# A change to a kernel

A Trainium2 kernel in raw Bass. Each change is traced through the code before it is run; then its result is given, and at the end why.

## The inputs

From the reference program:

~~~python
D_MODEL = 1024
BATCH = 1
SEQ = 256
DEPTH = 2
CHUNK = 64
Q_BLOCK = 128
D_SSM = 512
SSM_GROUP = 16
N_GROUPS = D_SSM // SSM_GROUP
STATE = 64
N_HEADS = 8
HEAD_DIM = 64
D_ATTN = N_HEADS * HEAD_DIM
IDX_HEADS = 8
IDX_DIM = 32
TOPK_MAX = 256
IDX_SCALE = (IDX_HEADS ** -0.5) * (IDX_DIM ** -0.5)
ATTN_SCALE = HEAD_DIM ** -0.5
N_BUCKETS = 32
MAX_DIST = 128
D_FF = 2816
N_BRANCH = 2
IN_SIZES = (D_SSM, D_ATTN, D_ATTN, D_ATTN, IDX_HEADS * IDX_DIM, IDX_DIM, IDX_HEADS, D_MODEL, D_MODEL)
D_IN = sum(IN_SIZES)
ALPHA = (2 * DEPTH) ** 0.25
BETA = (8 * DEPTH) ** -0.25
LN_EPS = 1e-5
kernel_name = "hybrid_s5_dsa_macaron_deepnorm"
_drawn_inputs = setup_inputs
def setup_inputs(seed: int = 0) -> dict:
    key = jax.random.key(seed)
    ks = jax.random.split(key, 24)
    nrm = lambda k, shape, scale: jax.random.normal(k, shape, jnp.float32) * scale
    L_ = DEPTH
    lam_im0 = jnp.pi * jnp.arange(STATE, dtype=jnp.float32)
    return {
        "x": nrm(ks[0], (BATCH, SEQ, D_MODEL), 1.0),
        "ffn1_w_up": nrm(ks[1], (L_, D_MODEL, 2 * D_FF), D_MODEL ** -0.5),
        "ffn1_w_down": nrm(ks[2], (L_, D_FF, D_MODEL), BETA * D_FF ** -0.5),
        "ln1_g": 1.0 + nrm(ks[3], (L_, D_MODEL), 0.02),
        "ln1_b": nrm(ks[4], (L_, D_MODEL), 0.02),
        "w_in": nrm(ks[5], (L_, D_MODEL, D_IN), D_MODEL ** -0.5),
        "ssm_lam_re": -0.5 + nrm(ks[6], (L_, N_GROUPS, STATE), 0.01),
        "ssm_lam_im": lam_im0 + nrm(ks[7], (L_, N_GROUPS, STATE), 0.01),
        "ssm_log_dt": jax.random.uniform(ks[8], (L_, N_GROUPS), jnp.float32,
                                         math.log(1e-3), math.log(1e-1)),
        "ssm_b_re": nrm(ks[9], (L_, N_GROUPS, STATE, SSM_GROUP), (2 * SSM_GROUP) ** -0.5),
        "ssm_b_im": nrm(ks[10], (L_, N_GROUPS, STATE, SSM_GROUP), (2 * SSM_GROUP) ** -0.5),
        "ssm_c_re": nrm(ks[11], (L_, N_GROUPS, SSM_GROUP, STATE), STATE ** -0.5),
        "ssm_c_im": nrm(ks[12], (L_, N_GROUPS, SSM_GROUP, STATE), STATE ** -0.5),
        "ssm_d": nrm(ks[13], (L_, D_SSM), 1.0),
        "ssm_w_glu": nrm(ks[14], (L_, D_SSM, D_SSM), D_SSM ** -0.5),
        "w_branch": nrm(ks[15], (L_, N_BRANCH, D_SSM, D_MODEL), BETA * D_SSM ** -0.5),
        "w_out": nrm(ks[16], (L_, D_MODEL, D_MODEL), BETA * D_MODEL ** -0.5),
        "ln2_g": 1.0 + nrm(ks[17], (L_, D_MODEL), 0.02),
        "ln2_b": nrm(ks[18], (L_, D_MODEL), 0.02),
        "ffn2_w_up": nrm(ks[19], (L_, D_MODEL, 2 * D_FF), D_MODEL ** -0.5),
        "ffn2_w_down": nrm(ks[20], (L_, D_FF, D_MODEL), BETA * D_FF ** -0.5),
        "ln3_g": 1.0 + nrm(ks[21], (L_, D_MODEL), 0.02),
        "ln3_b": nrm(ks[22], (L_, D_MODEL), 0.02),
        "rel_bias": nrm(ks[23], (N_BUCKETS, N_HEADS), 0.5),
    }
def setup_inputs(seed=0):
    import zlib
    import numpy as np
    out = dict(_drawn_inputs(seed))
    spreads = {}
    factors = {'ssm_lam_re': 64.0,
     'ssm_lam_im': 64.0,
     'ssm_log_dt': 64.0,
     'ssm_b_re': 64.0,
     'ssm_b_im': 64.0,
     'ssm_c_re': 64.0,
     'ssm_c_im': 64.0,
     'ssm_w_glu': 3.725,
     'rel_bias': 4.518}
    for name, (base, spread) in spreads.items():
        noise = np.random.default_rng([zlib.crc32(name.encode()), seed]).standard_normal(out[name].shape)
        drawn = base * np.exp(spread * noise) if base else spread * noise
        out[name] = __import__('jax').numpy.asarray(drawn.astype(out[name].dtype))
    for name, factor in factors.items():
        out[name] = (out[name] * factor).astype(out[name].dtype)
    return out
~~~

## The kernel

This version passes the check below. Parts that the changes do not touch are left out, as marked.

~~~python
import math
from contextlib import ExitStack
import concourse.bass as bass
from concourse import mybir
F32 = mybir.dt.float32
F32R = mybir.dt.float32r
BF16 = mybir.dt.bfloat16
ALU = mybir.AluOpType
ACT = mybir.ActivationFunctionType
P = 128
SEQ = 256
D = 1024
# ... lines 13 to 15 left out
D_SSM = 512
SSM_GROUP = 16
N_GROUPS = D_SSM // SSM_GROUP
STATE = 64
N_HEADS = 8
# ... lines 21 to 37 left out
NJ = N_GROUPS // 2
NQ = D_SSM // P
# ... lines 40 to 45 left out
PROJ = [("u", 0, 512), ("idx", 2048, 296), ("q", 512, 512), ("k", 1024, 512), ("v", 1536, 512),
        ("gs", 2344, 512), ("gs", 2856, 512), ("ga", 3368, 512), ("ga", 3880, 512)]
NPROJ = len(PROJ)
PROJ_Q = 4 * NPROJ
BRANCH_Q = D_ATTN // P
GLU_Q = D_SSM // P // 2
OUT_Q = KT
MIX_Q = PROJ_Q + 2 * BRANCH_Q + GLU_Q + OUT_Q
MIX0 = FFN_Q
FFN2_0 = MIX0 + MIX_Q
LAYER_Q = FFN2_0 + FFN_Q
GLU0 = MIX0 + PROJ_Q
BRA0 = GLU0 + GLU_Q
BRS0 = BRA0 + BRANCH_Q
OUT0 = BRS0 + BRANCH_Q
PEEL = 3
LOOP_I = (NC_UP - PEEL) // 2
OLD_C = 2
TURN_H = {0: 0, 2: 1}
PAIR_IN = [(2, 0, 0), (2, 0, 3)]
TURN_AT = [(1, 1, 1), (2, 0, 1)]
TURNED = {2: 0, 3: 6}
IDX_AT = [(2, 1, 1), (2, 1, 3), (3, 0, 2)]
OUT_AT = [(5, 1, 1), (6, 0, 1), (7, 1, 1), (8, 0, 1)]
# ... lines 70 to 76 stand in the diff
END_K = 5
END_PIECES = [(0, 512), (512, 1024)]
START = 1
COMBOS = N_HEADS * NT
N_PAIRS = N_HEADS // 2
IDX_BATCH = [(0, range(0, 8)), (1, range(0, 4)), (1, range(4, 8))]
KEYS = [P, SEQ]
NEG_FILL = -1e30
TAKEN = -3e38
INV_2PI = 1.0 / (2 * math.pi)
MAGIC = 1.5 * 2 ** 23
TWO_PI_PARTS = [6.28125, 0.0019340515136718750, 1.2556659146e-06]
def build(nc, A, out):
    sem = nc.alloc_semaphore
    def sb(name, shape, dt=F32):
        return nc.alloc_sbuf_tensor(name, shape, dt)
    raw = sb("raw", [P, RAW, QW])
    ring_at = (nc.sbuf_base + 31) // 32 * 32
    whi = sb("whi", [P, RING, QW], F32R)
    wlo = sb("wlo", [P, RING, QW], F32R)
    x = sb("x", [P, NT, D])
    x_hl = sb("x_hl", [P, KT, 2, SEQ], F32R)
    xh, xl = x_hl[:, :, 0, :], x_hl[:, :, 1, :]
    tab_at = (nc.sbuf_base + 31) // 32 * 32
    tab_c = sb("tab_c", [P, NJ, HALF])
    tab_s = sb("tab_s", [P, NJ, HALF])
    y_hl = nc.alloc_sbuf_tensor_at("y_hl", [P, 2, NQ, SEQ], F32R, offset=tab_at)
    ys_hl = nc.alloc_sbuf_tensor_at("ys_hl", [P, 2, NQ, SEQ], F32R, offset=tab_at + 4 * NJ * HALF)
    y_h, y_l, ys_h, ys_l = y_hl[:, 0], y_hl[:, 1], ys_hl[:, 0], ys_hl[:, 1]
    b_t = sb("b_t", [P, NQ, 4, P])
    c_t = sb("c_t", [P, 4, NJ, 32])
    k0_t = sb("k0_t", [P, NQ, P])
# ... lines 109 to 118 left out
    small = sb("small", [P, 24, NJ])
    d_col = sb("d_col", [P, NQ])
# ... lines 121 to 145 left out
    b_raw = place("b_raw", [P, 2, NJ, 32])
    at_t = place("at_t", [P, 2, NQ, P])
    tmp = place("tmp", [P, P])
    params = place("params", [P, 3, NJ])
# ... lines 150 to 155 left out
    u_t = place("u_t", [P, NQ, SEQ])
# ... lines 157 to 182 left out
    glu = place("glu", [P, NQ, SEQ])
    ps = nc.alloc_psum_tensor("ps", [P, 8, 512], F32)
    bias_rows = nc.dram_tensor("bias_rows", (N_HEADS, 512), F32, kind="Internal").ap()
    a_rows = nc.dram_tensor("a_rows", (2 * NJ, P), F32, kind="Internal").ap()
# ... lines 187 to 190 left out
    S = {}
    for name in ("first_landed first_hi first_lo hi_done split_done pe_used rest_done ident_landed const_landed affine_landed const_ready tok_ready "
                 "xt_done xh_done x_ready up_done silu_done h_ready ht_done hh_done h_split acc_done "
                 "var_ready rstd_ready dve_chain pool_chain out_done bias_built bias_stored "
                 "tab_ready gate_low up_low gate_sum gate_silu up_sum up_h par_landed b_landed c_landed d_landed lam_ready "
                 "angle_ready sincos_ready a_ready at_done at_read a_stored a_landed bc_landed bt_ready ct_ready cg_ready k0_done k0_ready ca_ready "
                 "proj_done proj_read pt_done pt_read bu_done bu_read decay_ready scan_done states_ready y_used "
                 "idx_done relu_done weighted idx_added mask_ready mask_set s_done neg_max_ready exp_done prt_done prt_read "
                 "pv_done inv_ready prob_ready yah_done ya_split bra_read y_sum gelu_done yh_done y_split gm_done "
                 "tanh_done glu_ready ysh_done ys_split brs_done bra_done merged_ready mt_done mh_done m_split").split():
        S[name] = sem(name)
# ... lines 202 to 204 left out
    BU, PV, TB, YB = 2, 3, 5, 6
    TP = [5, 3]
    PT = 6
    def tok(i):
        return slice(i * P, (i + 1) * P)
# ... lines 210 to 230 left out
    def by_tokens(f, c):
        return OLD_C * f + c
    def by_features(f, c):
        return (NC_UP - OLD_C) * f + c - OLD_C
    def halves(b, g):
        banks = slice(UP_BANKS[b][g], UP_BANKS[b][g] + 2)
# ... lines 237 to 267 left out
    with block:
        @block.sync
        def _(sp):
            def load(passed, s, pairs):
                if s >= RAW:
                    sp.wait_ge(S["split_done"], used(s - RAW + 1) + passed)
                for dst, src in pairs:
                    sp.dma_start(dst, src).then_inc(raw_landed[s % RAW], 16)
# ... lines 276 to 283 left out
            def load_affine(l, dst, names):
                for j, name in enumerate(names):
                    sp.dma_start(dst[:, j, :], A[name][bass.ds(l, 1), :].partition_broadcast(P)
# ... lines 287 to 324 left out
            for l in range(DEPTH):
# ... lines 326 to 329 left out
                for c, (_, col, w) in enumerate(PROJ):
                    for q in range(4):
                        s = tile(l, c) + q
                        load(0, s, [(rows(s, w)[:, kk, :], w_in[l, :, 2 * q + kk, col:col + w])
# ... lines 334 to 344 left out
                sp.wait_ge(S["ya_split"], N_PAIRS * (l + 1))
                load_affine(l, affine_mix, ("ln2_g", "ln2_b"))
                ffn(l, 2, 3 * l + 2, mix(l, FFN2_0))
            for half in range(2):
                cols = slice(512 * half, 512 * half + 512)
# ... lines 350 to 356 left out
        def _(act):
# ... lines 358 to 371 left out
            def h_hi(f, c):
                act.wait_ge(S["ht_done"], by_tokens(f, c) + 1)
# ... lines 374 to 387 left out
            def feature_chunk(i, f, s, c, b):
# ... lines 389 to 397 left out
                nc.scalar.copy(hh[:, bass.ds(2 * c, 2), :], halves(b, 1)[0]).then_inc(S["hh_done"], 1)
# ... lines 399 to 402 left out
            def store_a(l):
                act.wait_ge(S["at_done"], l + 1)
                nc.scalar.copy(tmp[0:2 * NJ, :], ps[0:2 * NJ, 1, 0:P]).then_inc(S["at_read"], 1)
                act.wait_ge(S["at_read"], l + 1)
                act.dma_start(a_rows, tmp[0:2 * NJ, :]).then_inc(S["a_stored"], 16)
# ... lines 408 to 414 left out
            def ffn(f, s0, prep):
                for c in range(OLD_C):
# ... lines 417 to 419 left out
                h_hi(f, OLD_C - 1)
                for c in range(OLD_C, PEEL):
# ... lines 422 to 425 left out
                for k in range(HK - RING):
                    splits(s0 + UP_Q + RING + k, 1)
                    if prep is not None and k == TURN_A_AT:
                        store_a(prep)
            def proj_read(l, c, t):
                wait_proj(act, l, c, t)
                name, col, w = PROJ[c]
                src = ps[:, proj_bank(c, t), :]
                ins = None
                if name == "u":
                    ins = nc.scalar.copy(stg[:, c % 2, t, :], src)
                elif name == "idx":
                    nh = IDX_HEADS * IDX_DIM
                    nc.scalar.copy(stg[:, c % 2, t, 0:nh], src[:, 0:nh])
                    nc.scalar.copy(stg[:, c % 2, t, nh:nh + P].rearrange("p (r n) -> p r n", r=4),
                                   src[:, nh:nh + IDX_DIM].unsqueeze(1).to_broadcast([P, 4, IDX_DIM]))
                    ins = nc.scalar.mul(wi[:, t, :], src[:, nh + IDX_DIM:w], IDX_SCALE)
                elif name == "v":
                    ins = nc.scalar.copy(v_sb[:, t, :], src)
                else:
                    b, half = (0 if name == "gs" else 1), (c - 5) % 2
                    if half == 0:
                        act.wait_ge(S["states_ready"], NQ * l + 2 * b + t + 1)
                    ins = nc.scalar.activation(gates[:, t, b, half * 512:half * 512 + 512], src, ACT.Tanh,
                                               scale=0.5)
                ins.then_inc(S["proj_read"], 1)
            def turned_read(l, c):
                for b in range(2):
                    wait_proj(act, l, c, b)
                    src = ps[:, TURNED[c] + b, :].rearrange("p (m n) -> p m n", m=2)
                    if PROJ[c][0] == "q":
                        ins = nc.scalar.mul(q_t[:, 2 * b:2 * b + 2, :], src, ATTN_SCALE)
                    else:
                        ins = nc.scalar.copy(k_t[:, 2 * b:2 * b + 2, :], src)
                    ins.then_inc(S["proj_read"], 1)
            def pt_read(l, c):
                for t in range(NT):
                    act.wait_ge(S["pt_done"], 4 * l + 2 * c + t + 1)
                    src = ps[:, PT + t, :].rearrange("p (k n) -> p k n", k=4)
                    if c == 1:
                        nc.scalar.copy(qi_t[:, :, tok(t)], src[:, 0:2, :])
                        ins = nc.scalar.copy(ki_t[:, tok(t)], src[:, 2, :])
                    else:
                        ins = nc.scalar.copy(u_t[:, :, tok(t)], src)
                    ins.then_inc(S["pt_read"], 1)
            def bu_copy(l, half):
                act.wait_ge(S["bu_done"], 2 * l + half + 1)
                for q in (2 * half, 2 * half + 1):
                    at = (q % 2) * SEQ
                    src = ps[:, BU:BU + 4, at:at + SEQ].rearrange("p r (v n) -> p v r n", v=2)
                    nc.scalar.copy(turned_in(q), src).then_inc(S["bu_read"], 1)
# ... lines 477 to 489 left out
            def load_bias(l, hd):
                src = bass.AP(bias_rows.tensor, hd * 512 + 1, [[1, P], [1, 3 * P]])
# ... lines 492 to 496 left out
                act.dma_start(bias_g[:, hd % 2, :], src).then_inc(g_landed[hd % 2], 16)
            def exp_probs(l, p):
# ... lines 499 to 506 left out
                if p + 1 < N_PAIRS:
                    load_bias(l, 2 * p + 2)
                    load_bias(l, 2 * p + 3)
            def set_masks():
                for e in range(2):
                    ins = nc.scalar.copy(ps[:, score_bank(e), 0:3 * P], mask[:, :])
                ins.then_inc(S["mask_set"], 1)
            def prt_read(l, p):
                act.wait_ge(S["prt_done"], N_PAIRS * l + p + 1)
                if p > 0:
                    act.wait_ge(S["pv_done"], N_PAIRS * l + p)
                for e in range(2):
                    ins = nc.scalar.copy(prob_t[:, e, :, :],
                                         ps[:, TP[e], 0:3 * P].rearrange("p (k n) -> p k n", n=P))
                ins.then_inc(S["prt_read"], 1)
            def normalize(l, p):
                act.wait_ge(S["inv_ready"], N_PAIRS * l + p + 1)
# ... lines 524 to 529 left out
            def ya_hi(l, p):
                act.wait_ge(S["pv_done"], N_PAIRS * l + p + 1)
# ... lines 532 to 534 left out
            def mixer(l):
# ... lines 536 to 546 left out
                relu_read(l, 0)
                splits(s + 8, 2)
                relu_read(l, 1)
                turned_read(l, 2)
                splits(s + 10, 2)
                relu_read(l, 2)
                splits(s + 12)
                turned_read(l, 3)
                load_bias(l, 0)
                load_bias(l, 1)
                proj_read(l, 4, 0)
                splits(s + 16)
                proj_read(l, 4, 1)
                load_table(ACT.Exp)
                proj_read(l, 5, 0)
                splits(s + 20, 2)
                proj_read(l, 5, 1)
                def gelu(g):
                    cols = slice(2 * g, 2 * g + 2)
                    act.wait_ge(S["y_sum"], 2 * l + g + 1)
                    nc.scalar.activation(u_t[:, cols, :], u_t[:, cols, :], ACT.Gelu_apprx_tanh
                                         ).then_inc(S["gelu_done"], 1)
                    act.wait_ge(S["gelu_done"], 2 * l + g + 1)
# ... lines 570 to 576 stand in the diff
                    p, rest = divmod(j - SCORES_AT, 4)
                    if rest == 0 and 0 <= p < N_PAIRS:
                        exp_probs(l, p)
                    if rest == 1 and 1 <= p < N_PAIRS:
                        ya_hi(l, p - 1)
# ... lines 582 to 597 stand in the diff
                for g in range(2):
                    if g == 0:
                        act.wait_ge(S["gm_done"], l + 1)
                    else:
                        act.wait_ge(S["pe_used"], used(mix(l, GLU0 + GLU_Q)))
                    nc.scalar.activation(glu[:, 2 * g:2 * g + 2, :],
                                         ps[:, 6 + g, :].rearrange("p (k n) -> p k n", k=2), ACT.Tanh,
                                         scale=0.5).then_inc(S["tanh_done"], 1)
                for g in range(2):
                    act.wait_ge(S["glu_ready"], 2 * l + g + 1)
                    nc.scalar.mul(ys_h[:, 2 * g:2 * g + 2, :], glu[:, 2 * g:2 * g + 2, :], 0.5
                                  ).then_inc(S["ysh_done"], 1)
                splits(mix(l, GLU0 + RING), GLU_Q)
                splits(mix(l, BRA0 + RING), BRANCH_Q)
                def m_hi(t):
                    act.wait_ge(S["mt_done"], NT * l + t + 1)
                    nc.scalar.mul(xh[:, :, tok(t)], merged_view(t), 0.5).then_inc(S["mh_done"], 1)
                m_hi(0)
                splits(mix(l, BRS0 + RING))
                m_hi(1)
                transition(3 * l + 2, mix(l, FFN2_0))
            def columns_hi(i, half):
                act.wait_ge(xt_landed[2 * i + half], 16)
# ... lines 621 to 644 left out
        def _(pe):
# ... lines 646 to 660 left out
            def h_transpose(f, c):
# ... lines 662 to 666 left out
                ins.then_inc(S["ht_done"], 1)
# ... lines 668 to 688 left out
                    pe.wait_ge(S["h_split"], steps(f, c - 2) + 1)
# ... lines 690 to 705 left out
            def opening():
                def product(a, ring, q, k, t, start=False, stop=False):
# ... lines 708 to 712 left out
                product(xh, whi, 0, 0, 0, start=True)
                pe.wait_ge(S["x_ready"], part(0, 0, 0))
                product(xl, whi, 0, 0, 0)
                pe.wait_ge(S["first_lo"], 1)
                product(xh, wlo, 0, 0, 0)
                pe.wait_ge(S["hi_done"], 1)
                product(xh, whi, 0, 1, 0)
                product(xl, whi, 0, 1, 0)
                wait_split(0)
                product(xh, wlo, 0, 1, 0)
                pe.wait_ge(S["xh_done"], part(0, 1, 0))
                for k in range(2):
                    product(xh, whi, 0, k, 1, start=k == 0)
                    product(xh, wlo, 0, k, 1)
                pe.wait_ge(S["x_ready"], part(0, 1, 0))
                for k in range(2):
                    ins = product(xl, whi, 0, k, 1)
                ins.then_inc(S["pe_used"], 1)
                for q in range(1, 4):
                    for t in range(NT):
# ... lines 733 to 735 left out
                        for k in (2 * q, 2 * q + 1):
                            for a in (xh, xl):
                                product(a, whi, q, k, t)
                        if t == 0:
                            wait_split(q)
                        for k in (2 * q, 2 * q + 1):
                            ins = product(xh, wlo, q, k, t, stop=k == KT - 1)
# ... lines 743 to 760 left out
            def last_tiles(s, k0, n, t, ah, al):
                for half in range(2):
                    cols = slice(half * 512, half * 512 + 512)
# ... lines 764 to 775 left out
                        pe.wait_ge(S["h_split"], steps(f, k // 2) + 1)
                    wait_split(s + k)
                    wide_k(s + k, k, 0, ah, al, ACC[0], n - 1)
                pe.wait_ge(S["h_split"], steps(f, NC_UP - 1) + 1)
# ... lines 780 to 784 left out
                    if prep is not None:
                        pe.wait_ge(S["at_read"], prep + 1)
                        pe.wait_ge(S["k0_ready"], prep + 1)
                    x_transpose(stage, 0)
                    last_tiles(s, n - LAST_K, n, 1, ah, al)
                else:
                    end_tiles(s, n - END_K, n, ah, al)
            def end_tiles(s, k0, n, ah, al):
                def piece(bank, a, b, tiles, start=False):
                    at = a % 512 if bank else 0
                    for k in tiles:
                        ins = split_mm(ps[:, bank, at:at + b - a], ah[:, k, tok(1)], al[:, k, tok(1)],
                                       whi[:, (s + k) % RING, a:b], wlo[:, (s + k) % RING, a:b],
                                       start and k == tiles[0], k == n - 1)
                        if bank == 0 or b - a == 512 and k >= n - END_K and k < n - LAST_K and a == 512:
                            ins.then_inc(S["pe_used"], 1)
                    return ins
                piece(ACC[1], 0, 512, range(k0, n)).then_inc(S["acc_done"], 1)
                piece(ACC[1] + 1, 512, 1024, range(k0, n - LAST_K))
                piece(ACC[1] + 1, 512, 768, range(n - LAST_K, n)).then_inc(S["rest_done"], 1)
                piece(0, 768, 1024, range(n - LAST_K, n), True)
            def turn_a(l, f):
                pe.wait_ge(S["a_ready"], l + 1)
                pe.wait_ge(S["h_split"], steps(f, NC_UP - 1) + 1)
# ... lines 809 to 815 stand in the diff
                            rows = slice(32 * r, 32 * r + 32)
                            ins = nc.tensor.matmul(ps[rows, 0, 32 * q:32 * q + 32], b_raw[:, v, 4 * q + r, :],
                                                   c_t[:, v, 4 * q + r, :], start=v == 0, stop=v == 1)
                ins.then_inc(S["k0_done"], 1)
            def ffn(f, stage, s0, following, prep):
                if f == 0:
                    opening()
                else:
                    first_chunks(f, s0, stage)
                for c in range(OLD_C, PEEL):
                    feature_chunk(0, f, s0 + 4 * c, c, c % 2, c == OLD_C)
                with pe.Fori(0, LOOP_I) as i:
                    for e in range(2):
                        feature_chunk(i, f, s0 + 4 * (PEEL + e), 2 * i + PEEL + e, (PEEL + e) % 2)
                s = s0 + UP_Q
                pe.wait_ge(S["h_split"], steps(f, NC_UP - 2) + 1)
                for k in range(HK - RING):
                    wait_split(s + k)
                    for t in range(NT):
                        ins = wide_k(s + k, k, t, hh, hl, ACC[t], HK - 1)
                    ins.then_inc(S["pe_used"], 1)
                    if prep is not None and k == TURN_A_AT:
                        turn_a(prep, f)
# ... lines 839 to 846 left out
                        ins = nc.tensor.transpose(ps[:, PT + t, k * P:k * P + P],
                                                  stg[:, c % 2, t, k * P:k * P + P], ident[:, :])
                    ins.then_inc(S["pt_done"], 1)
            def ssm_in(l, half):
                if half == 0:
                    pe.wait_ge(S["pt_read"], 4 * l + 2)
                    pe.wait_ge(S["bt_ready"], l + 1)
                    pe.wait_ge(S["proj_read"], 2 * NPROJ * l + 4)
                else:
                    pe.wait_ge(S["bu_read"], NQ * l + 2)
                for q in (2 * half, 2 * half + 1):
                    u = u_t[:, q, :].rearrange("p (c e) -> p c e", e=2)
                    for v in range(2):
                        at = (q % 2) * SEQ + v * HALF
                        for e in range(2):
                            for r in range(4):
                                rows = slice(32 * r, 32 * r + 32)
                                ins = nc.tensor.matmul(ps[:, BU + r, at:at + HALF],
                                                       b_t[rows, q, 2 + v if e == 0 else v, :], u[rows, :, e],
                                                       start=e == 0, stop=e == 1)
                ins.then_inc(S["bu_done"], 1)
            def ssm_out(l, q):
                pe.wait_ge(S["states_ready"], NQ * l + q + 1)
# ... lines 870 to 876 stand in the diff
                for e in range(2):
                    for v in range(2):
                        for r in range(4):
                            ins = nc.tensor.matmul(ps[32 * r:32 * r + 32, YB + e, cols],
                                                   c_t[:, (2 if e == 0 else 0) + v, 4 * q + r, :],
                                                   h_st[:, q % 2, v, r, e:e + HALF], start=e == 1 and v == 0,
                                                   stop=v == 1)
                ins.then_inc(S["y_used"], 1)
            def idx_scores(l, n):
                i, heads = IDX_BATCH[n]
                if n == 0:
                    pe.wait_ge(S["pt_read"], 4 * l + 4)
                    pe.wait_ge(S["bu_read"], NQ * (l + 1))
                else:
                    pe.wait_ge(S["relu_done"], len(IDX_BATCH) * l + n)
                for hd in heads:
                    rows = slice(32 * (hd % 4), 32 * (hd % 4) + 32)
                    at = hd // 4 * P if n == 0 else 0
                    ins = nc.tensor.matmul(ps[:, BU + hd % 4, at:at + KEYS[i]], qi_t[rows, hd // 4, tok(i)],
                                           ki_t[rows, 0:KEYS[i]], start=True, stop=True)
                ins.then_inc(S["idx_done"], 1)
            def att_scores(l, p):
                if p == 0:
                    pe.wait_ge(S["proj_read"], 2 * NPROJ * l + 8)
                    pe.wait_ge(S["mask_ready"], NT * (l + 1))
                else:
                    pe.wait_ge(S["mask_set"], (N_PAIRS - 1) * l + p)
# ... lines 904 to 907 left out
                for i in range(NT):
                    for e in range(2):
                        rows = slice(64 * e, 64 * e + 64)
# ... lines 911 to 914 left out
            def prob_transpose(l, p):
                pe.wait_ge(S["prob_ready"], N_PAIRS * l + p + 1)
                if p > 0:
                    pe.wait_ge(S["ya_split"], N_PAIRS * l + p)
# ... lines 919 to 923 left out
            def att_values(l, p):
                pe.wait_ge(S["prt_read"], N_PAIRS * l + p + 1)
                for k in range(NT):
                    for e in range(2):
                        hd, dims = 2 * p + e, slice(HEAD_DIM * e, HEAD_DIM * e + HEAD_DIM)
                        keys = slice((2 * p + e) * HEAD_DIM, (2 * p + e + 1) * HEAD_DIM)
# ... lines 930 to 932 left out
            def attention(l, j):
                p, last = divmod(j - SCORES_AT, 4)
                if last == 0 and 0 <= p < N_PAIRS:
                    att_scores(l, p)
                p, last = divmod(j - TRANSPOSE_AT, 4)
                if last == 0 and 0 <= p < N_PAIRS:
                    prob_transpose(l, p)
                p, last = divmod(j - VALUES_AT, 4)
                if j == LAST_VALUES_AT:
                    att_values(l, N_PAIRS - 1)
                if last == 0 and 0 <= p < N_PAIRS - 1:
# ... lines 944 to 996 left out
            def mixer(l):
# ... lines 998 to 1026 left out
                pe.wait_ge(S["ya_split"], N_PAIRS * (l + 1))
# ... lines 1028 to 1081 left out
        def _(dve):
# ... lines 1083 to 1099 left out
            def x_lo(stage, i, halves=range(2)):
                for half in halves:
                    k = slice(4 * half, 4 * half + 4)
# ... lines 1103 to 1105 left out
            def h_lo(f, c):
                dve.wait_ge(S["hh_done"], steps(f, c) + 1)
                k = slice(2 * c, 2 * c + 2)
# ... lines 1109 to 1121 left out
            def feature_chunk(i, f, s, c, b):
# ... lines 1123 to 1137 left out
                k = bass.ds(2 * c, 2)
                nc.vector.tensor_tensor(hl[:, k, :], halves(b, 1)[0], f32(hh[:, k, :]), ALU.subtract
                                        ).then_inc(S["h_split"], 1)
            def norm(n, s_end, i, aff, between=None):
                if n == 0:
                    dve.wait_ge(x_landed[i], 16)
                for j in range(2):
                    cols = slice(512 * j, 512 * j + 512)
# ... lines 1146 to 1160 left out
                for j in range(2):
                    cols = slice(512 * j, 512 * j + 512)
# ... lines 1163 to 1205 left out
            def negate_c(l):
                dve.wait_ge(S["c_landed"], 16 * (l + 1))
                nc.vector.tensor_scalar(c_t[:, 3, :, :], c_t[:, 3, :, :], -1.0, None, ALU.mult
                                        ).then_inc(S["ct_ready"], 1)
            def prepare_k0(l):
                dve.wait_ge(S["k0_done"], l + 1)
                for r in range(4):
                    rows = slice(32 * r, 32 * r + 32)
                    ins = nc.vector.tensor_copy(k0_t[rows, :, rows],
                                                ps[rows, 0, 0:P].rearrange("p (q n) -> p q n", q=NQ))
                ins.then_inc(S["k0_ready"], 1)
            def ffn(f, s0, prep):
                if prep is not None:
                    clamp(prep)
                for c in range(OLD_C):
                    token_chunk(f, s0 + 4 * c, c)
                h_lo(f, OLD_C - 1)
                for c in range(OLD_C, PEEL):
# ... lines 1224 to 1229 left out
                for k in range(HK - RING):
                    splits(s0 + UP_Q + RING + k, 1)
                    if prep is not None and k == READ_K0_AT:
                        prepare_k0(prep)
            def ssm_turn(l, q, first=None, second=None):
                dve.wait_ge(S["bu_read"], NQ * l + q + 1)
                if q == 0:
                    dve.wait_ge(S["tab_ready"], l + 1)
                if q >= 2:
                    dve.wait_ge(S["y_used"], NQ * l + q - 1)
                co = quarter(tab_c, q).unsqueeze(1).to_broadcast([P, 2, 4, HALF])
                si = quarter(tab_s, q).unsqueeze(1).to_broadcast([P, 2, 4, HALF])
# ... lines 1242 to 1250 left out
            def ssm_scan(l, q):
                dve.wait_ge(S["decay_ready"], NQ * l + q + 1)
# ... lines 1253 to 1282 left out
            def att_logits(l, p):
                dve.wait_ge(S["s_done"], N_PAIRS * l + p + 1)
                if p > 0:
                    dve.wait_ge(S["prt_done"], N_PAIRS * l + p)
                for e in range(2):
                    dve.wait_ge(g_landed[e], 16 * (N_PAIRS * l + p + 1))
                    for i in range(NT):
                        a, cols = NT * (2 * p + e) + i, slice(i * P, i * P + KEYS[i])
# ... lines 1291 to 1298 left out
            def invert(l, p):
                dve.wait_ge(S["exp_done"], N_PAIRS * l + p + 1)
                cols = slice(2 * NT * p, 2 * NT * p + 2 * NT)
                nc.vector.reciprocal(inv_sum[:, cols], row_sum[:, cols]).then_inc(S["inv_ready"], 1)
            def ya_lo(l, p):
                dve.wait_ge(S["yah_done"], N_PAIRS * l + p + 1)
                nc.vector.tensor_tensor(ya_l[:, p, :], ps[:, PV, 0:SEQ], f32(ya_h[:, p, :]), ALU.subtract
                                        ).then_inc(S["ya_split"], 1)
            def mixer(l):
# ... lines 1308 to 1331 left out
                for j in range(SLOTS):
                    p, rest = divmod(j - SCORES_AT, 4)
# ... lines 1334 to 1337 left out
                    if rest == 0 and 0 <= p < N_PAIRS:
# ... lines 1339 to 1362 left out
                    if j == 18:
                        dve.wait_ge(S["y_used"], NQ * (l + 1))
                        dve.wait_ge(S["d_landed"], 16 * (l + 1))
                        for q in range(NQ):
# ... lines 1367 to 1372 left out
                    if j == 19:
                        splits(s + 29, 1)
                        for g in range(2):
                            dve.wait_ge(S["yh_done"], 2 * l + g + 1)
                            k = slice(2 * g, 2 * g + 2)
# ... lines 1378 to 1386 left out
                for g in range(2):
                    dve.wait_ge(S["tanh_done"], 2 * l + g + 1)
                    k = slice(2 * g, 2 * g + 2)
# ... lines 1390 to 1392 left out
                for g in range(2):
                    dve.wait_ge(S["ysh_done"], 2 * l + g + 1)
                    k = slice(2 * g, 2 * g + 2)
# ... lines 1396 to 1429 left out
            def columns_lo(i, half):
                k = slice(4 * half, 4 * half + 4)
# ... lines 1432 to 1462 left out
        def _(pool):
# ... lines 1464 to 1483 left out
            def k(n, cols=NJ):
                return cst[:, n:n + 1].to_broadcast([P, cols])
# ... lines 1486 to 1490 left out
            def m(n):
                return small[:, n, :]
            def gather_bias():
                pool.wait_ge(S["const_landed"], 16)
                for b, a, e in BIAS_RUNS:
                    ins = nc.gpsimd.tensor_tensor(bias_sb[:, a:e], bias_tab[:, b:b + 1].to_broadcast([N_HEADS, e - a]),
                                                  cst[0:N_HEADS, 14:15].to_broadcast([N_HEADS, e - a]), ALU.mult)
# ... lines 1498 to 1500 left out
            def prepare(l):
# ... lines 1502 to 1504 left out
                if l > 0:
                    pool.wait_ge(S["x_ready"], part(3 * l - 1, NT - 1, 1))
                pool.dma_start(params[:, :, :], A["ssm_params"][l]).then_inc(S["par_landed"], 16)
                pool.dma_start(d_col[:, :], A["ssm_d_cols"][l]).then_inc(S["d_landed"], 16)
                pool.wait_ge(S["par_landed"], 16 * (l + 1))
                pool.wait_ge(S["lam_ready"], l + 1)
                lr, li, dt, zi, w1, w2 = m(0), m(1), m(2), m(3), m(8), m(9)
                op(dt, k(2), params[:, 2, :], ALU.pow)
                op(w1, lr, dt, ALU.mult)
                op(m(10), k(2), w1, ALU.pow)
                op(zi, params[:, 1, :], dt, ALU.mult)
                op(w1, zi, k(3), ALU.mult)
                op(w1, w1, k(4), ALU.add)
                op(w1, w1, k(5), ALU.add)
                for n in range(3):
                    op(w2, w1, k(6 + n), ALU.mult)
                    op(zi, zi, w2, ALU.add)
                op(m(4), zi, k(1), ALU.mult)
                op(m(5), m(4), k(12), ALU.add, S["angle_ready"])
                pool.dma_start(b_raw[:, :, :, :], A["ssm_b_rows"][l]).then_inc(S["b_landed"], 16)
                pool.dma_start(c_t[:, 2:4, :, :], A["ssm_c_rows"][l]).then_inc(S["c_landed"], 16)
                pool.dma_start(b_t[:, :, 0:2, :], A["ssm_b_cols"][l]).then_inc(S["bc_landed"], 16)
                if l == 0:
# ... lines 1528 to 1534 stand in the diff
                    op(dr, dr, t, ALU.subtract if sign == 1 else ALU.add)
# ... lines 1536 to 1543 stand in the diff
                    op(m(20), sr, si_, ALU.mult)
                    op(dr, w1, w2, ALU.subtract)
                    op(di, m(20), k(13), ALU.mult)
                square(m(18), m(19), co, si)
                square(co, si, m(18), m(19))
                ar, ai = m(11), m(12)
                op(ar, mag, co, ALU.mult)
                op(ai, mag, si, ALU.mult)
                op(w1, lr, lr, ALU.mult)
                op(w2, params[:, 1, :], params[:, 1, :], ALU.mult)
                op(w1, w1, w2, ALU.add)
                op(m(13), w1, k(11), ALU.pow)
                op(m(15), ar, k(11), ALU.add)
                op(w1, m(15), lr, ALU.mult)
                op(w2, ai, params[:, 1, :], ALU.mult)
                op(w1, w1, w2, ALU.add)
                op(m(16), w1, m(13), ALU.mult)
                op(w1, ai, lr, ALU.mult)
                op(w2, m(15), params[:, 1, :], ALU.mult)
                op(w1, w1, w2, ALU.subtract)
                op(m(17), w1, m(13), ALU.mult)
                op(m(14), mag, mag, ALU.mult)
                square(m(18), m(19), co, si)
# ... lines 1567 to 1580 stand in the diff
                    step = min(NJ, 4 * P // n)
                    for j in range(0, NJ, step):
                        js = slice(j, j + step)
                        pr = m(now[0])[:, js].unsqueeze(2).to_broadcast([P, step, n])
                        pi = m(now[1])[:, js].unsqueeze(2).to_broadcast([P, step, n])
                        t = h[:, 1, :, :].rearrange("p t n -> p (t n)")[:, 0:step * n].rearrange(
                            "p (j n) -> p j n", j=step)
                        c0, s0 = tab_c[:, js, 0:n], tab_s[:, js, 0:n]
                        c1, s1 = tab_c[:, js, n:2 * n], tab_s[:, js, n:2 * n]
                        nc.gpsimd.tensor_tensor(c1, c0, pr, ALU.mult)
                        op(t, s0, pi, ALU.mult)
                        op(c1, c1, t, ALU.subtract)
                        nc.gpsimd.tensor_tensor(s1, c0, pi, ALU.mult)
                        op(t, s0, pr, ALU.mult)
                        op(s1, s1, t, ALU.add, S["tab_ready"] if 2 * n == HALF and j + step == NJ else None)
                    n *= 2
                    if n < HALF:
# ... lines 1598 to 1617 stand in the diff
                a = m(14)[:, 4 * q:4 * q + 4].unsqueeze(2).to_broadcast([P, 4, HALF])
                one = cst[:, 14:15].unsqueeze(2).to_broadcast([P, 4, HALF])
                zero = spare[:, 2:3].to_broadcast([P, 4])
                op(decay[:, q % 2, :, :], a, one, ALU.mult)
                op(decay[:, q % 2, :, 0], zero, zero, ALU.mult, S["decay_ready"])
            def rotate_back(l, q):
                pool.wait_ge(S["scan_done"], NQ * l + q + 1)
                if q > 0:
                    pool.wait_ge(S["states_ready"], NQ * l + q)
                if q >= 2:
                    pool.wait_ge(S["y_used"], NQ * l + q - 1)
                co, si = quarter(tab_c, q), quarter(tab_s, q)
                g = turned_in(q)
                g_re, g_im = g[:, 0], g[:, 1]
                h_re, h_im = h_st[:, q % 2, 0, :, 1:], h_st[:, q % 2, 1, :, 1:]
                nc.gpsimd.tensor_tensor(h_re, co, g_re, ALU.mult)
                op(h_tmp[:, :, :], si, g_im, ALU.mult)
                op(h_re, h_re, h_tmp[:, :, :], ALU.subtract)
                nc.gpsimd.tensor_tensor(h_im, si, g_re, ALU.mult)
                op(h_tmp[:, :, :], co, g_im, ALU.mult)
                op(h_im, h_im, h_tmp[:, :, :], ALU.add, S["states_ready"])
            def states(l):
                pool.wait_ge(S["tok_ready"], ready(3 * l + 1))
                zero = spare[:, 2:3].to_broadcast([P, 16]).rearrange("p (b v r) -> p b v r", b=2, v=2)
                op(h_st[:, :, :, :, 0], zero, zero, ALU.mult)
                make_decay(l, 0)
                make_decay(l, 1)
                pool.wait_ge(S["split_done"], used(mix(l, MIX0 + RING + 16)))
                for q in range(NQ):
                    rotate_back(l, q)
                    if q + 2 < NQ:
                        make_decay(l, q + 2)
            prepare(0)
            for l in range(DEPTH):
                rstd_of(3 * l)
                states(l)
                rstd_of(3 * l + 1)
# ... lines 1655 to 1661 stand in the diff
    import numpy as np
    def states(name):
        return np.asarray(inputs[name]).reshape(DEPTH, NJ, 2, STATE).transpose(0, 2, 3, 1).reshape(DEPTH, P, NJ)
    def blocks(re, im):
        rows = np.zeros((DEPTH, 2, STATE, 2, NJ, 2, SSM_GROUP), np.float32)
        for v, name in enumerate((re, im)):
            a = np.asarray(inputs[name])
            a = a if name.startswith("ssm_b") else a.transpose(0, 1, 3, 2)
            a = a.reshape(DEPTH, NJ, 2, STATE, SSM_GROUP)
            for g in range(2):
                rows[:, g, :, v, :, g, :] = a[:, :, g].transpose(0, 2, 1, 3)
        return rows.reshape(DEPTH, P, 2, NJ, 2 * SSM_GROUP)
    def turned(rows):
        return rows.reshape(DEPTH, P, 2, NQ, 4, 32).transpose(0, 4, 5, 3, 2, 1).reshape(DEPTH, P, NQ, 2, P)
    b_rows = blocks("ssm_b_re", "ssm_b_im")
    log_dt = np.broadcast_to(np.asarray(inputs["ssm_log_dt"]).reshape(DEPTH, NJ, 2).transpose(0, 2, 1)[:, :, None, :],
                             (DEPTH, 2, STATE, NJ)).reshape(DEPTH, P, NJ)
    params = np.stack([states("ssm_lam_re"), states("ssm_lam_im"), log_dt], axis=2)
    d_cols = np.asarray(inputs["ssm_d"]).reshape(DEPTH, NQ, P).transpose(0, 2, 1)
    return {"ssm_params": params, "ssm_d_cols": d_cols, "ssm_b_rows": b_rows, "ssm_b_cols": turned(b_rows),
            "ssm_c_rows": blocks("ssm_c_re", "ssm_c_im")}
def bias_runs():
    import numpy as np
# ... lines 1685 to 1714 left out
~~~

## The check

Each version is built for the chip and then run in the instruction-level simulator with its race detector on. The run must end, and the outputs must be finite and agree with the reference within bounds. A version can fail by a data race, a semaphore race, a deadlock, NaN or inf, wrong values, a read of memory that it has not written, or a refusal by the build. The simulator fills memory that was never written with NaN and refuses most reads of bytes that still belong to an earlier tile.

## Change 1, to the kernel above

~~~diff
--- before.py
+++ after.py
@@ -70,7 +70,7 @@
 ATT_C = 6
 SCORES_AT, TRANSPOSE_AT, VALUES_AT = 3, 7, 8
 LAST_VALUES_AT = 22
-GATE_TILES = {1: 22, 2: 23, 8: 24, 13: 27, 16: 28, 17: 29, 18: 30, 20: 31, 21: 32, 22: 33, 23: 34}
+GATE_TILES = {1: 22, 4: 23, 8: 24, 13: 27, 16: 28, 17: 29, 19: 30, 20: 31, 21: 32, 22: 33, 23: 34}
 READ_AT = {4: (6, 0), 8: (6, 1), 12: (7, 0), 17: (7, 1), 20: (8, 0), 23: (8, 1)}
 SLOTS = 8 * (NPROJ - ATT_C)
 LAST_K = 3
@@ -570,7 +570,7 @@
                     nc.scalar.copy(y_h[:, cols, :], u_t[:, cols, :]).then_inc(S["yh_done"], 1)
                 for j in range(SLOTS):
                     p, rest = divmod(j - TRANSPOSE_AT, 4)
-                    if rest == 0 and 0 <= p < N_PAIRS:
+                    if rest == 0 and 0 <= p < N_PAIRS - 1:
                         prt_read(l, p)
                     if j == 11:
                         splits(s + 25, 2)
@@ -582,16 +582,19 @@
                     if j == LAST_VALUES_AT:
                         ya_hi(l, N_PAIRS - 1)
                     if rest == 1 and 0 <= p < N_PAIRS:
+                        if p == 0:
+                            set_masks()
                         normalize(l, p)
-                        if p + 1 < N_PAIRS:
+                        if 0 < p < N_PAIRS - 1:
                             set_masks()
-                        else:
+                        if p + 1 == N_PAIRS:
                             load_table(ACT.Gelu_apprx_tanh)
                     if j in READ_AT:
                         proj_read(l, *READ_AT[j])
                     if j in GATE_TILES:
                         splits(s + GATE_TILES[j], 1)
                     if j == 18:
+                        prt_read(l, N_PAIRS - 1)
                         gelu(0)
                         gelu(1)
                 splits(s + 35, 1)
@@ -809,7 +812,7 @@
                 nc.tensor.transpose(ps[:, 1, 0:P], tmp[:, :], ident[:, :]).then_inc(S["at_done"], 1)
             def direct_terms(l):
                 pe.wait_ge(S["b_landed"], 16 * (l + 1))
-                pe.wait_ge(S["cg_ready"], NQ * (l + 1))
+                pe.wait_ge(S["cg_ready"], l + 1)
                 for q in range(NQ):
                     for v in range(2):
                         for r in range(4):
@@ -870,7 +873,7 @@
                 if q == 0:
                     pe.wait_ge(S["proj_read"], 2 * NPROJ * l + 8)
                     pe.wait_ge(S["k0_ready"], l + 1)
-                    pe.wait_ge(S["ca_ready"], NQ * (l + 1))
+                    pe.wait_ge(S["ca_ready"], l + 1)
                 cols = slice(q * HALF, (q + 1) * HALF)
                 nc.tensor.matmul(ps[:, YB, cols], k0_t[:, q, :],
                                  u_t[:, q, :].rearrange("p (c e) -> p c e", e=2)[:, :, 0], start=True, stop=False)
@@ -1528,7 +1531,7 @@
                     gather_bias()
                 pool.wait_ge(S["sincos_ready"], l + 1)
                 si, co, mag = m(6), m(7), m(10)
-                product = tmp[:, :].rearrange("p (j n) -> p j n", j=4)
+                scratch = h[:, 1, :, :].rearrange("p t n -> p (t n)")
                 def cmul(dr, di, ar_, ai_, br, bi, t, sign=1, done=None):
                     nc.gpsimd.tensor_tensor(dr, ar_, br, ALU.mult)
                     op(t, ai_, bi, ALU.mult)
@@ -1536,8 +1539,8 @@
                     nc.gpsimd.tensor_tensor(di, ar_, bi, ALU.mult)
                     op(t, ai_, br, ALU.mult)
                     op(di, di, t, ALU.add if sign == 1 else ALU.subtract, done)
-                def col(n, js):
-                    return m(n)[:, js].unsqueeze(2).to_broadcast([P, 4, 32])
+                def col(n):
+                    return m(n).unsqueeze(2).to_broadcast([P, NJ, 32])
                 def square(dr, di, sr, si_):
                     op(w1, sr, sr, ALU.mult)
                     op(w2, si_, si_, ALU.mult)
@@ -1567,14 +1570,13 @@
                 op(tab_c[:, :, 0:1], k(14).unsqueeze(2), k(14).unsqueeze(2), ALU.mult)
                 op(tab_s[:, :, 0:1], tab_c[:, :, 0:1], tab_c[:, :, 0:1], ALU.subtract)
                 pool.wait_ge(S["ct_ready"], l + 1)
-                for q in range(NQ):
-                    js = slice(4 * q, 4 * q + 4)
-                    cmul(c_t[:, 0, js, :], c_t[:, 1, js, :], col(16, js), col(17, js), c_t[:, 2, js, :],
-                         c_t[:, 3, js, :], product, -1, S["cg_ready"])
-                    pool.wait_ge(S["cg_ready"], NQ * l + q + 1)
+                pool.wait_ge(S["ht_done"], OLD_C * (l + 1))
+                by_pair = scratch.rearrange("p (j n) -> p j n", j=NJ)
+                cmul(c_t[:, 0, :, :], c_t[:, 1, :, :], col(16), col(17), c_t[:, 2, :, :], c_t[:, 3, :, :],
+                     by_pair, -1, S["cg_ready"])
                 op(tmp[:, 0:NJ], ar, k(14), ALU.mult)
                 op(tmp[:, NJ:2 * NJ], ai, k(14), ALU.mult, S["a_ready"])
-                pool.wait_ge(S["ht_done"], OLD_C * (l + 1))
+                pool.wait_ge(S["cg_ready"], l + 1)
                 now, then = (18, 19), (21, 22)
                 n = 1
                 while n < HALF:
@@ -1598,20 +1600,17 @@
                         square(m(then[0]), m(then[1]), m(now[0]), m(now[1]))
                         now, then = then, now
                 pool.wait_ge(S["tab_ready"], l + 1)
+                cmul(c_t[:, 2, :, :], c_t[:, 3, :, :], col(11), col(12), c_t[:, 0, :, :], c_t[:, 1, :, :],
+                     by_pair, -1, S["ca_ready"])
+                pool.wait_ge(S["ca_ready"], l + 1)
                 pool.wait_ge(S["a_stored"], 16 * (l + 1))
                 for r in range(4):
                     src = bass.AP(a_rows.tensor, r * P, [[0, 32], [NJ * P, 2], [4 * P, NQ], [1, P]])
                     pool.dma_start(at_t[32 * r:32 * r + 32, :, :, :], src).then_inc(S["a_landed"], 16)
-                for q in range(NQ):
-                    js = slice(4 * q, 4 * q + 4)
-                    cmul(c_t[:, 2, js, :], c_t[:, 3, js, :], col(11, js), col(12, js), c_t[:, 0, js, :],
-                         c_t[:, 1, js, :], product, -1, S["ca_ready"])
-                    pool.wait_ge(S["ca_ready"], NQ * l + q + 1)
                 pool.wait_ge(S["a_landed"], 64 * (l + 1))
                 pool.wait_ge(S["bc_landed"], 16 * (l + 1))
-                t = h[:, 1, :, :].rearrange("p t n -> p (t n)").rearrange("p (q n) -> p q n", q=NQ)
                 cmul(b_t[:, :, 2, :], b_t[:, :, 3, :], at_t[:, 0, :, :], at_t[:, 1, :, :], b_t[:, :, 0, :],
-                     b_t[:, :, 1, :], t, 1, S["bt_ready"])
+                     b_t[:, :, 1, :], scratch.rearrange("p (q n) -> p q n", q=NQ), 1, S["bt_ready"])
             def make_decay(l, q):
                 if q >= 2:
                     pool.wait_ge(S["scan_done"], NQ * l + q - 1)
@@ -1655,7 +1654,7 @@
                 if l + 1 < DEPTH:
                     prepare(l + 1)
                 rstd_of(3 * l + 2)
-TURN_A_AT, READ_K0_AT = 2, 3
+TURN_A_AT, READ_K0_AT = 4, 5
 _INS = ["x", "ffn1_w_up", "ffn1_w_down", "ln1_g", "ln1_b", "w_in", "ssm_w_glu", "w_branch", "w_out",
         "ln2_g", "ln2_b", "ffn2_w_up", "ffn2_w_down", "ln3_g", "ln3_b"]
 def ssm_layout(inputs):
~~~

### Trace

1. The hunks, in order.
 - `GATE_TILES`: tile 23 moves from slot 2 to slot 4, tile 30 from slot 18 to slot 19. Touches `whi`, `raw`, `hi_done`.
 - ACT loop: the slot rule now covers `prt_read` for p = 0..2 only.
 - ACT loop: `set_masks()` for p = 0 precedes `normalize`. `prt_read(l, 3)` moves to the end of slot 18, before the gelus. Touches the score banks, `TP` banks, `prob_t`, `mask_set`, `prt_read`.
 - PE: `cg_ready` and `ca_ready` thresholds go from 4(l+1) to l+1.
 - Pool: `product` (a view of `tmp`) is replaced by `scratch`, a view of `h[:, 1]`. `col` now covers all 16 columns.
 - Pool: four `cg` cmuls become one, and the `ht_done` wait moves in front of it.
 - Pool: four `ca` cmuls become one, placed before the `a_rows` loads. The `b_t` cmul uses `scratch`.
 - `TURN_A_AT, READ_K0_AT` go from 2, 3 to 4, 5.

2. Tile 23 at slot 4. In one ACT slot, `READ_AT` runs before `GATE_TILES`, so `proj_read(l, 6, 0)` at slot 4 precedes the split. Could PE need that tile to finish chunk 6, t = 0? That pass uses chunk tiles 24 to 27. If `s` is `MIX0 + RING`, as `splits(mix(l, GLU0 + RING), ...)` suggests, `s + 23` is tile 23 + RING. RING = 4 would make it tile 27 and deadlock. However, the unchanged code reads (7, 0) at slot 12 and splits `s + 27` at slot 13. With RING = 4 that tile would be 31, needed by (7, 0), so the passing kernel excludes 4. `END_K = 5` tiles held in the ring also suggest at least 5. At 5, `s + 23` is tile 28, first needed in chunk 7. This closes on that reading.

3. Tile 30 at slot 19 and `prt_read(l, 3)` at slot 18. PE issues `prob_transpose(3)` at slot 7 + 12 = 19. ACT now waits for `prt_done` before it splits `s + 30`. With RING = 5 that is tile 35, the q = 3 tile of chunk 8, whose t = 0 pass falls in slots 16 to 19. If PE runs `attention(l, 19)` after that product, the two wait for each other. If attention comes first, or RING is 6 or more, nothing blocks. RING and PE's slot loop are left out, so this remains possible rather than shown.
   `prob_ready` for p = 3 comes from `normalize(l, 3)`: j - 3 = 13, so slot 16, ahead of slot 18. The `pv_done` guard for p = 3 refers to values issued at slot 16, also earlier. The `gelu` waits follow `y_used`, whose PE placement is left out.

4. Masks. Slot 4 now runs `set_masks()` and then `normalize(l, 0)`. Slots 8 and 12 run it after normalize, and slot 16 runs none. That is three increments per layer, against `(N_PAIRS - 1) * l + p`, so the thresholds still match. Is the score bank still being read at slot 4? DVE reads it in `att_logits(0)`. ACT ran `exp_probs(0)` at slot 3, whose body is left out but which the name `neg_max_ready` ties to the DVE result. Any read by exp itself precedes the copy on the same engine, and ScalarE's queue is strict FIFO by the Trainium skill's PSUM page. FIFO alone would not settle this; the tie through `neg_max_ready` is what puts the copy behind DVE's read. No fault is shown here.

5. Semaphore counts. The single `cg` cmul passes `S["cg_ready"]` as `done` once, as does the `ca` cmul. `cmul` hands `done` to its last op only, so each semaphore rises by one per layer: 1 at l = 0, 2 at l = 1. PE waits l + 1 for both, and pool waits l + 1 for both. No wait with a factor of NQ on these two remains among the printed lines. This closes.

6. Shapes. `h[:, 1]` flattened was previously rearranged to q = 4 by 128 for the `b_t` cmul, so it holds 512 elements. `by_pair` is 16 by 32 = 512, equal to `c_t[:, 0, :, :]`, and `m(n)` is [P, 16] broadcast to [P, 16, 32]. All of it is SBUF, legal for GpSimd. This closes.

7. Ownership of `h[:, 1]`. The first scratch write now follows `pool.wait_ge(S["ht_done"], OLD_C * (l + 1))`: 2 during f = 0 and 4 during f = 1, after the transposes of both token chunks. Could that earlier wait form a cycle? The transposes belong to the first chunks, while PE asks for `a_ready` only after the up loop, at k = 4. DVE's `clamp` precedes its token chunks, but pool issues the `par_landed` load and passes `lam_ready` earlier. The `cg` cmul's last op is awaited through `cg_ready` before the table loop rewrites scratch. `tab_ready` is awaited before the `ca` cmul, and `ca_ready` before the `b_t` cmul. These reuses are ordered.

8. `c_t`. The `ca` cmul reads halves 0 and 1 and writes halves 2 and 3. PE's `direct_terms` reads only `c_t[:, v]` with v = 0, 1, so the concurrent accesses are reads. The inputs in halves 2 and 3 were consumed before `cg_ready`. This closes.

9. `tmp`. Who writes it now? Pool writes `tmp[:, 0:NJ]` and `tmp[:, NJ:2 * NJ]`, columns 0 to 31. ACT's `store_a` writes `tmp[0:2 * NJ, :]`, but only after `at_done`. PE reads in `turn_a`: `nc.tensor.transpose(ps[:, 1, 0:P], tmp[:, :], ident[:, :])`, all 128 columns.
   Before the change, `product = tmp[:, :].rearrange("p (j n) -> p j n", j=4)` was 4 by 32 = 128 columns, and every `cg` cmul wrote all of it through `op(t, ...)`. That was the initialisation of columns 32 to 127. With `product` gone, no printed line writes those columns before the first transpose at l = 0, f = 0.
   `a_ready` only orders columns 0 to 31. ACT copies only PSUM rows 0 to 31, which derive from tmp columns 0 to 31, so NaN in the other columns need not reach a result. The operand read still covers 96 columns of unwritten bytes in each partition. Could another `place` tenant have filled them? The mixer's tenants have not run when layer 0 is prepared; the placement and the three hidden lines of `prepare` are left out. On the printed lines the read is uninitialised on every schedule.

10. Later turn. `TURN_A_AT` is 4 on both PE and ACT, so `store_a` still follows the matching split. `READ_K0_AT` is 5, within HK - RING trips since HK = D_FF / 128 = 22. The call of `direct_terms` is left out. Moving the turn later does not write the missing columns.

11. Weighing. The certain item is step 9: the transpose of `tmp[:, :]` keeps its full width while its only full-width writer was removed. It is met in the first FFN. The possible cycle of step 3 lies in the first mixer, later, and depends on RING and PE's slot order. The forecast is a failure by reading never-written SBUF in `turn_a(0, 0)`. The remaining doubt is a hidden writer of those columns.

Verdict before the run: it reads memory that it has not written, or goes out of bounds (chance of passing: 22 in 100).

### Result

The version passed the check. It also gave the right result on a Trainium2 chip.

## Why change 1 passed

A near version failed with a data race:

~~~text
RaceCondition: Single-core race (core 0)
READ(tmp_59) without proper synchronization with prior op WRITE(tmp_59) which is Pool instruction #217, but this READ is only synchronized with Pool instructions through #134.
Prior Instruction I-10284 :  PL TensorTensor out=[dt.float32@tmp_59_set:[[128, 128], [1, 128]]] in=[dt.float32@small_set+192:[[384, 128], [1, 4], [0, 32]], dt.float32@c_t_set:[[2048, 128], [1, 128]]] op=AluOpType.mult  update:S[pool_chain]++1
[cut]
~~~

From that version to this one (the hunks that bear on the fault; 3 others are left out):

~~~diff
--- before.py
+++ after.py
@@ -1532,5 +1532,5 @@
                 pool.wait_ge(S["sincos_ready"], l + 1)
                 si, co, mag = m(6), m(7), m(10)
-                product = tmp[:, :].rearrange("p (j n) -> p j n", j=4)
+                scratch = h[:, 1, :, :].rearrange("p t n -> p (t n)")
                 def cmul(dr, di, ar_, ai_, br, bi, t, sign=1, done=None):
                     nc.gpsimd.tensor_tensor(dr, ar_, br, ALU.mult)
@@ -1571,12 +1571,11 @@
                 op(tab_s[:, :, 0:1], tab_c[:, :, 0:1], tab_c[:, :, 0:1], ALU.subtract)
                 pool.wait_ge(S["ct_ready"], l + 1)
-                for q in range(NQ):
-                    js = slice(4 * q, 4 * q + 4)
-                    cmul(c_t[:, 0, js, :], c_t[:, 1, js, :], col(16, js), col(17, js), c_t[:, 2, js, :],
-                         c_t[:, 3, js, :], product, -1, S["cg_ready"])
-                    pool.wait_ge(S["cg_ready"], NQ * l + q + 1)
+                pool.wait_ge(S["ht_done"], OLD_C * (l + 1))
+                by_pair = scratch.rearrange("p (j n) -> p j n", j=NJ)
+                cmul(c_t[:, 0, :, :], c_t[:, 1, :, :], col(16), col(17), c_t[:, 2, :, :], c_t[:, 3, :, :],
+                     by_pair, -1, S["cg_ready"])
                 op(tmp[:, 0:NJ], ar, k(14), ALU.mult)
                 op(tmp[:, NJ:2 * NJ], ai, k(14), ALU.mult, S["a_ready"])
-                pool.wait_ge(S["ht_done"], OLD_C * (l + 1))
+                pool.wait_ge(S["cg_ready"], l + 1)
                 now, then = (18, 19), (21, 22)
                 n = 1
@@ -1602,19 +1601,15 @@
                         now, then = then, now
                 pool.wait_ge(S["tab_ready"], l + 1)
-                for q in range(NQ):
-                    js = slice(4 * q, 4 * q + 4)
-                    cmul(c_t[:, 2, js, :], c_t[:, 3, js, :], col(11, js), col(12, js), c_t[:, 0, js, :],
-                         c_t[:, 1, js, :], product, -1, S["ca_ready"])
-                    pool.wait_ge(S["ca_ready"], NQ * l + q + 1)
-                    if q == 0:
-                        pool.wait_ge(S["a_stored"], 16 * (l + 1))
-                        for r in range(4):
-                            src = bass.AP(a_rows.tensor, r * P, [[0, 32], [NJ * P, 2], [4 * P, NQ], [1, P]])
-                            pool.dma_start(at_t[32 * r:32 * r + 32, :, :, :], src).then_inc(S["a_landed"], 16)
+                cmul(c_t[:, 2, :, :], c_t[:, 3, :, :], col(11), col(12), c_t[:, 0, :, :], c_t[:, 1, :, :],
+                     by_pair, -1, S["ca_ready"])
+                pool.wait_ge(S["ca_ready"], l + 1)
+                pool.wait_ge(S["a_stored"], 16 * (l + 1))
+                for r in range(4):
+                    src = bass.AP(a_rows.tensor, r * P, [[0, 32], [NJ * P, 2], [4 * P, NQ], [1, P]])
+                    pool.dma_start(at_t[32 * r:32 * r + 32, :, :, :], src).then_inc(S["a_landed"], 16)
                 pool.wait_ge(S["a_landed"], 64 * (l + 1))
                 pool.wait_ge(S["bc_landed"], 16 * (l + 1))
-                t = h[:, 1, :, :].rearrange("p t n -> p (t n)").rearrange("p (q n) -> p q n", q=NQ)
                 cmul(b_t[:, :, 2, :], b_t[:, :, 3, :], at_t[:, 0, :, :], at_t[:, 1, :, :], b_t[:, :, 0, :],
-                     b_t[:, :, 1, :], t, 1, S["bt_ready"])
+                     b_t[:, :, 1, :], scratch.rearrange("p (q n) -> p q n", q=NQ), 1, S["bt_ready"])
             def make_decay(l, q):
                 if q >= 2:
~~~

The place most easily broken is `tmp`. Pool puts the `a` values there. PE reads all of it in `nc.tensor.transpose(ps[:, 1, 0:P], tmp[:, :], ident[:, :])`, and ACT rewrites 32 rows and stores them.

In the near version the `ca` cmul for q = 0 used `product`, a view of `tmp`, and ran before `pool.wait_ge(S["a_stored"], 16 * (l + 1))`. The message's write has `small_set+192`, which is 12 × 16, so `col(12)`. With `c_t_set` at offset 0 this is cmul's second write of `t` at q = 0. The unordered read is likely PE's transpose: its `a_ready` wait covers Pool only up to the `a` values, earlier than #217.

The kernel before the change used `tmp` too, but its `a_stored` wait stood ahead of every `ca` cmul.

Here the `ca` cmul still precedes that wait, but its temporary is `by_pair`, a view of `scratch = h[:, 1, :, :]...`, so it never touches `tmp`. The new owner is safe because `pool.wait_ge(S["ht_done"], OLD_C * (l + 1))` now stands before the first scratch write, and `cg_ready`, `tab_ready` and `ca_ready` separate its successive uses. The deciding rule, that a read and a write of the same bytes need a synchronised order, comes from the message.

The trace in hindsight. What went wrong is the forecast drawn from step 9. Step 9 found that `product` had been the printed full-width writer of `tmp`, and concluded that on the printed lines "the read is uninitialised on every schedule". Step 11 then called this the certain item and forecast a failure from it, although `place` and lines of `prepare` are not printed. The check does list a read of never-written memory among the ways to fail, but the pass means only that it did not refuse this one.

The step was right that NaN there need not reach a result. Output row m of the transpose depends only on column m of `tmp`, and ACT copies only `ps[0:2 * NJ, 1, 0:P]`, rows 0 to 31, from the columns Pool writes. The printed code does not show what, if anything, wrote the other columns.

Step 9 also missed what the edit cured or kept safe: `tmp` being overwritten before `a_stored`. Step 3's possible cycle did not occur. The reuse orders in steps 7 and 8 hold.

To carry over. When a scratch view moves to another buffer and a wait moves past its uses, check old and new buffers against every reader on other engines. For a wide read of bytes whose printed writer is gone, do not call it certain while the placement and some of the code are unseen. Following which output rows are consumed tells whether values can go wrong, not whether the read is allowed.
